# A change to a kernel

A Trainium2 kernel in Tile for eight cores. Each change is traced through the code before it is run; then its result is given, and at the end why.

## The inputs

From the reference program:

~~~python
D_MODEL = 1024
BATCH = 1
SEQ = 256
DEPTH = 2
GRID_W = 64
CTX_LEN = 256
N_EVEN = (DEPTH + 1) // 2
N_ODD = DEPTH // 2
EPS = 1e-6
N_MOD = 6
A_HEADS = 8
A_KV_HEADS = 2
A_GROUP = A_HEADS // A_KV_HEADS
A_HEAD_DIM = 64
ROPE_THETA = 10000.0
Q_BLOCK = 128
B_HEADS = 4
B_DK = 64
B_DV = 128
B_GATE_RANK = 16
B_GATE_TAU = 16.0
B_CHUNK = 64
AB_SIZES = (A_HEADS * A_HEAD_DIM, A_KV_HEADS * A_HEAD_DIM, A_KV_HEADS * A_HEAD_DIM,
            B_HEADS * B_DK, B_HEADS * B_DK, B_HEADS * B_DV, B_HEADS * B_DV,
            B_GATE_RANK, B_GATE_RANK)
AB_WIDTH = sum(AB_SIZES)
AB_OUT = A_HEADS * A_HEAD_DIM + B_HEADS * B_DV
C_HEADS = 16
C_HEAD_DIM = 64
C_WIDTH = C_HEADS * C_HEAD_DIM
NA_ROWS = 8
NA_COLS = 16
D_FF = 3584
N_EXPERTS = 8
TOP_K = 2
kernel_name = 'hybrid_dit_gqa_gla_natten_moe'
_drawn_inputs = setup_float32
def setup_float32(seed: int = 0) -> dict:
    key = jax.random.key(0)
    keys = iter(jax.random.split(key, 40))
    def nrm(shape, s):
        return jax.random.normal(next(keys), shape, jnp.float32) * s
    def gain(shape):
        return 1.0 + nrm(shape, 0.02)
    d = D_MODEL
    return {
        'x': nrm((BATCH, SEQ, d), 1.0),
        'c': nrm((BATCH, d), 1.0),
        'ctx': nrm((BATCH, CTX_LEN, d), 1.0),
        'c_ctx': nrm((d,), 1.0),
        'w_mod': nrm((DEPTH, d, N_MOD * d), 0.5 * d ** -0.5),
        'b_mod': nrm((DEPTH, N_MOD * d), 0.01),
        'g_norm1': gain((DEPTH, d)),
        'g_norm2': gain((DEPTH, d)),
        'w_in_ab': nrm((N_EVEN, d, AB_WIDTH), d ** -0.5),
        'g_q': gain((N_EVEN, A_HEAD_DIM)),
        'g_k': gain((N_EVEN, A_HEAD_DIM)),
        'w_a2_f': nrm((N_EVEN, B_GATE_RANK, B_HEADS * B_DK), B_GATE_RANK ** -0.5),
        'b_a_f': nrm((N_EVEN, B_HEADS * B_DK), 0.1),
        'w_a2_b': nrm((N_EVEN, B_GATE_RANK, B_HEADS * B_DK), B_GATE_RANK ** -0.5),
        'b_a_b': nrm((N_EVEN, B_HEADS * B_DK), 0.1),
        'g_gla': gain((N_EVEN, B_DV)),
        'w_out_ab': nrm((N_EVEN, AB_OUT, d), AB_OUT ** -0.5),
        'w_ff_gate': nrm((N_EVEN, d, D_FF), d ** -0.5),
        'w_ff_up': nrm((N_EVEN, d, D_FF), d ** -0.5),
        'w_ff_down': nrm((N_EVEN, D_FF, d), D_FF ** -0.5),
        'w_in_c': nrm((N_ODD, d, 3 * C_WIDTH), d ** -0.5),
        'rpb_c': nrm((N_ODD, C_HEADS, 2 * NA_ROWS - 1, 2 * NA_COLS - 1), 0.02),
        'w_out_c': nrm((N_ODD, C_WIDTH, d), C_WIDTH ** -0.5),
        'w_router': nrm((N_ODD, d, N_EXPERTS), d ** -0.5),
        'w_moe_gate': nrm((N_ODD, N_EXPERTS, d, D_FF), d ** -0.5),
        'w_moe_up': nrm((N_ODD, N_EXPERTS, d, D_FF), d ** -0.5),
        'w_moe_down': nrm((N_ODD, N_EXPERTS, D_FF, d), D_FF ** -0.5),
        'g_final': gain((d,)),
    }
def setup_float32(seed=0):
    import zlib
    import numpy as np
    out = dict(_drawn_inputs(seed))
    spreads = {}
    factors = {'g_norm1': 4.998,
     'g_norm2': 2.668,
     'g_q': 8.0,
     'g_k': 8.0,
     'b_a_f': 5.122,
     'w_a2_b': 2.733,
     'b_a_b': 5.179,
     'g_gla': 6.938,
     'rpb_c': 50.052,
     'g_final': 9.683}
    for name, (base, spread) in spreads.items():
        noise = np.random.default_rng([zlib.crc32(name.encode()), seed]).standard_normal(out[name].shape)
        drawn = base * np.exp(spread * noise) if base else spread * noise
        out[name] = __import__('jax').numpy.asarray(drawn.astype(out[name].dtype))
    for name, factor in factors.items():
        out[name] = (out[name] * factor).astype(out[name].dtype)
    return out
def setup_inputs():
    return {k: jnp.asarray(v).astype(jnp.bfloat16) for k, v in setup_float32(0).items()}
~~~

## The kernel

This version passes the check below. Parts that the changes do not touch are left out, as marked.

~~~python
import contextlib
import numpy as np
from concourse import mybir
import concourse.bass as bass
BF = mybir.dt.bfloat16
F16 = mybir.dt.float16
F32 = mybir.dt.float32
ACT = mybir.ActivationFunctionType
OP = mybir.AluOpType
AX = mybir.AxisListType
GR = [list(range(8))]
ALL = ("core_a", "core_b", "hbm")
# ... lines 13 to 28 left out
def _const_tables():
    p = np.arange(128)
    same = (p[:, None] // 64) == (p[None, :] // 64)
    ident = np.eye(128)
# ... lines 33 to 36 left out
    str_f = (same & (p[:, None] > p[None, :])) / 16.0
    str_b = (same & (p[:, None] < p[None, :])) / 16.0
    su = (p[:, None] < p[None, :]) * 1.0
    iota = np.broadcast_to(np.arange(512), (128, 512))
    c16 = np.concatenate([rev, tri_f, tri_b, str_f, str_b, su, iota], axis=1).astype(np.float16)
    t = np.arange(256)
    inv = np.power(10000.0, -np.arange(16, dtype=np.float32) / 16)
    ang = np.concatenate([(t // 64)[:, None] * inv, (t % 64)[:, None] * inv], axis=1)
    cos, sin = np.cos(ang), np.sin(ang)
    rope = np.zeros((128, 512), np.float32)
    for d in range(128):
        rope[d, 0:256] = cos[:, d % 64 // 2]
        rope[d, 256:512] = sin[:, d % 64 // 2] * (-1.0 if d % 2 == 0 else 1.0)
    cols = np.arange(64)
    start = np.clip(cols - 8, 0, 48)
    inwin = (cols[None, :] >= start[:, None]) & (cols[None, :] < start[:, None] + 16)
    mask = np.where(inwin, 0.0, -1e30)[63 - (p % 64)]
    return c16, mask.astype(np.float32), ident.astype(np.float16), rope.astype(np.float16)
# ... lines 55 to 61 stand in the diff
    c16_np, c32_np, id_np, rope_np = _const_tables()
    c16_d = nc.inline_tensor(c16_np, name="c16tab")
    c32_d = nc.inline_tensor(c32_np, name="c32tab")
    id_d = nc.inline_tensor(id_np, name="idtab")
    rope_d = nc.inline_tensor(rope_np, name="ropetab")
    strm = [0]
    def coll(out, in_, pat, mode, last=None):
        strm[0] = (strm[0] + 1) % 3
        with tc.collective(replica_groups=GR, shared_outs=[out], sems=1, stream="s%d" % strm[0]) as cc:
            (r,) = cc.sems
            inc = cc.remote_dma_broadcast_einops(out, in_, remote_sem=r, **{mode: pat})
            if last is not None:
                sent(last, cc.last_trigger)
            cc.wait_inc(r, inc, acquire=[out])
    with tc.sbuf_pool(name="keep", bufs=1) as K, tc.psum_pool(name="ps", bufs=8) as PS, contextlib.ExitStack() as late:
        early = contextlib.ExitStack()
        cur = [early.enter_context(tc.sbuf_pool(name="early", bufs=1))]
        def tile(shape, dt, name, tag=None, bufs=1):
            return cur[0].tile(shape, dt, name=name, tag=tag or name, bufs=bufs)
        def ps(name, dt=F32, n=512):
            return PS.tile([128, n], dt, name=name, tag="b")
        def b8(name, dt=F16):
            return tile([128, 4096], dt, name, "b8", 2 if len(slots) == 3 else 1)
# ... lines 85 to 89 left out
        epst = K.tile([128, 2], F32, name="epst")
        V.memset(epst[:, 0:1], EPS)
        V.memset(epst[:, 1:2], EPS / 256.0)
        def rstd(out, in_, scale=1.0, row0=0, e=0, tmp=None):
            n = out.shape[0]
            tmp = out if tmp is None else tmp
            S.activation(tmp, in_, ACT.Ln, bias=epst[row0:row0 + n, e:e + 1], scale=scale)
            return S.activation(out, tmp, ACT.Exp, scale=-0.5)
        ld, lda = SY.dma_start, S.dma_start
        idt = K.tile([128, 128], F16, name="idt")
        rowsA = tile([128, 128], BF, "rowsA")
        rowsB = tile([40, 128], BF, "rowsB")
        lda(out=rowsA[96:104, :], in_=ins["c_ctx"].rearrange("(k i) -> k i", i=128))
        lda(out=rowsA[104:112, :], in_=ins["c"][0].rearrange("(k i) -> k i", i=128))
        slots = [K.tile([128, 11264], BF, name="slot%d" % i) for i in range(3)]
        xt = b8("xt", BF)
        xtv = xt[:].rearrange("p (t d) -> p t d", d=1024)
        def ld_x(t):
            ld(out=xtv[:, t, :], in_=ins["ctx" if t < 2 else "x"][0][128 * (t % 2):128 * (t % 2) + 128, :])
        ld(out=idt[:], in_=id_d[:])
        for t in range(3):
            ld_x(t)
        S.preload_act_table_set(NL)
        pid = SY.partition_id()
        wm0 = tile([128, 8, 256], BF, "wm0", "b4", 2)
        ld(out=wm0[:], in_=ins["w_mod"][0][:, bass.ds(pid * 256, 256)].rearrange("(k p) c -> p k c", p=128))
        ld_x(3)
        lda(out=rowsA[0:96, :], in_=ins["b_mod"].rearrange("l (t i) -> (l t) i", i=128))
        lda(out=rowsB[0:16, :], in_=ins["g_norm1"].rearrange("l (t i) -> (l t) i", i=128))
        lda(out=rowsB[16:32, :], in_=ins["g_norm2"].rearrange("l (t i) -> (l t) i", i=128))
        lda(out=rowsB[32:40, :], in_=ins["g_final"].rearrange("(t i) -> t i", i=128))
        gqk = tile([128, 1], BF, "gqk")
        for j, nm in enumerate(("g_q", "g_k")):
            lda(out=gqk[64 * j:64 * j + 64, :], in_=ins[nm][0].rearrange("(a b) -> a b", b=1))
        whole = contextlib.ExitStack()
        whole.enter_context(tc.manual_schedule(engines={mybir.EngineType.PE}))
        attn = contextlib.ExitStack()
        attn.enter_context(tc.manual_schedule(engines={mybir.EngineType.Activation, mybir.EngineType.DVE}))
        c16 = K.tile([128, 1280], F16, name="c16")
        wab = tile([128, 8, 640], BF, "wab")
        w_in = ins["w_in_ab"][0]
        gates = K.tile([128, 128], BF, name="gates")
        flags = K.tile([128, 64], F32, name="flags")
        held = [0]
        def sent(src, trigger):
            i = held[0]
            held[0] += 1
            p0 = src.start_partition()
            g = flags[p0:p0 + 1, i:i + 1]
            with tc.issue_after(trigger.ins):
                G.tensor_copy(g, src)
            hold(g)
        def hold(src):
            i = held[0]
            held[0] += 1
            p0 = src.start_partition()
            g = gates[p0:p0 + 1, 2 * i:2 * i + (2 if src.dtype == F32 else 1)]
            ld(out=g if src.dtype == BF else g.bitcast(src.dtype), in_=src)
        def ld_in(dst, off, n=64):
            ld(out=wab[:, :, dst:dst + n], in_=w_in[:, bass.ds(off, n)].rearrange("(k p) c -> p k c", p=128))
        ident = idt[:]
        identb = K.tile([128, 128], BF, name="identb")
        V.tensor_copy(identb[:], ident)
        onf = K.tile([128, 128], F16, name="onf")
        V.memset(onf[:], 1.0)
# ... lines 155 to 159 left out
        iv = ident.rearrange("p (i b) -> p i b", b=2)
        sv = swm[:].rearrange("p (i b) -> p i b", b=2)
        G.tensor_copy(sv[:, :, 0], iv[:, :, 1])
        G.tensor_copy(sv[:, :, 1], iv[:, :, 0])
        on128 = K.tile([128, 64], BF, name="on128")
        V.memset(on128[:], 1.0 / 128)
        on1k = K.tile([128, 128], BF, name="on1k")
        V.memset(on1k[:], 1.0 / 1024)
        G.memset(wab[:, :, 544:576], 0.0)
        tpA = ps("tpA", BF)
        PE.transpose(tpA[:, 0:16], rowsA[96:112, :], identb[96:112, 96:112])
        cT = K.tile([128, 8, 2], BF, name="cT")
        sc_ = tile([128, 16], F32, "sc_")
        V.tensor_scalar(sc_[:], tpA[:, 0:16], -80.0, None, OP.max)
        S.activation(sc_[:], sc_[:], ACT.Exp, scale=-1.0)
        S.activation(sc_[:], sc_[:], ACT.Ln, bias=1.0)
        S.activation(sc_[:], sc_[:], ACT.Exp, scale=-1.0)
        V.tensor_tensor(cT[:].rearrange("p k w -> p w k"), sc_[:].rearrange("p (w k) -> p w k", w=2),
                        tpA[:, 0:16].rearrange("p (w k) -> p w k", w=2), OP.mult)
        wx = ps("warm")
        for _ in range(6):
            PE.matmul(wx[:], identb[:], xtv[:, 0, 0:512], start=True, stop=True)
# ... lines 182 to 188 left out
        for t in range(4):
# ... lines 190 to 192 left out
            else:
                V.scalar_tensor_tensor(junk[:], xtv[:, t, :], 1.0, xtv[:, t, :], OP.mult, OP.mult, accum_out=ssx[:, t:t + 1])
        m0 = tile([128, 4], F32, "m0")
        S.copy(m0[:], mp0[:, 0:4])
        e0 = tile([128, 8, 4], F32, "e0")
        coll(e0[:], m0[:], "R p f -> S p R f", "repeat")
# ... lines 199 to 201 left out
        ld(out=wab[:, :, 512:544], in_=w_in[:, 2304:2336].rearrange("(k p) c -> p k c", p=128))
# ... lines 203 to 210 left out
        ld(out=rope[:], in_=rope_d[:])
        ld(out=c16[:], in_=c16_d[:])
        w2 = tile([33, 128], BF, "w2")
        G.memset(w2[:], 0.0)
        ld(out=w2[0:16, 0:64], in_=ins["w_a2_f"][0])
        ld(out=w2[16:32, 64:128], in_=ins["w_a2_b"][0])
        ld(out=w2[32:33, 0:64], in_=ins["b_a_f"][:, :])
        ld(out=w2[32:33, 64:128], in_=ins["b_a_b"][:, :])
        gg = tile([128, 1], BF, "gg")
        ld(out=gg[64:128, :], in_=ins["g_gla"][0].rearrange("(a b) -> a b", b=1))
        c32 = tile([128, 64], F32, "c32")
        ld(out=c32[:], in_=c32_d[:])
        xo = tile([64, 1024], BF, "xo")
        ld(out=xo[0:32, :], in_=ins["ctx"][0][bass.ds(pid * 32, 32), :])
        ld(out=xo[32:64, :], in_=ins["x"][0][bass.ds(pid * 32, 32), :])
        wm1a = slots[0][:, 0:4096]
        ld(out=wm1a.rearrange("p (k c) -> p k c", k=8),
           in_=ins["w_mod"][0][:, bass.ds(pid * 512 + 2048, 512)].rearrange("(k p) c -> p k c", p=128))
        wm1b = slots[1][:, 0:3072]
        ld(out=wm1b.rearrange("p (k c) -> p k c", k=8),
           in_=ins["w_mod"][1][:, bass.ds(pid * 768, 384)].rearrange("(k p) c -> p k c", p=128))
        wm1c = slots[1][:, 3072:6144]
        ld(out=wm1c.rearrange("p (k c) -> p k c", k=8),
           in_=ins["w_mod"][1][:, bass.ds(pid * 768 + 384, 384)].rearrange("(k p) c -> p k c", p=128))
# ... lines 235 to 238 left out
        iota = c16[:, 768:1280]
# ... lines 240 to 247 left out
        mod1 = K.tile([128, 48, 2], F32, name="mod1")
# ... lines 249 to 304 left out
        def warm(n):
            w = ps("warm")
            for _ in range(n):
                PE.matmul(w[:], ident, iota, start=True, stop=True)
# ... lines 309 to 382 left out
        def sm_diag(sm):
            V.reciprocal(sm[:], sm[:])
            dg = tile([128, 128], F16, "dg", "dg", 4)
# ... lines 386 to 497 left out
        def ffn_loads(g, u, d, i):
            gu = slots[i][:, 0:7168].rearrange("p (k c) -> p k c", k=8)
            wd = slots[i][:, 7168:11264].rearrange("p (f d) -> p f d", f=4)
# ... lines 501 to 511 left out
        GATE = {0: ((0, 0, 1), (1, 1, 0)), 1: ((0, 1, 1), (1, 2, 0)), 2: ((0, 2, 1), (1, 3, 0)), 3: ((0, 3, 1),)}
        SLOT = (0, 1, 3, 4, 2, 0, 1, 3)
        ew = {}
        def expert(e):
            gu, wd, todo = ffn_loads(ins["w_moe_gate"][0, e], ins["w_moe_up"][0, e], ins["w_moe_down"][0, e], SLOT[e])
# ... lines 517 to 520 left out
        wo = K.tile([128, 8, 1024], BF, name="wo", tag="wo", bufs=1)
# ... lines 522 to 545 left out
        wr = K.tile([128, 8, 8], BF, name="wr")
        ld(out=wr[:], in_=ins["w_router"][0].rearrange("(k p) e -> p k e", p=128))
        early.close()
        cur[0] = late.enter_context(tc.sbuf_pool(name="late", bufs=1, reuse_waits="tile"))
# ... lines 550 to 574 left out
        def spread(src, name, nseg=2):
            o = K.tile([128, 8, nseg, 32], F16, name=name)
            spl.append(G.tensor_copy(o[:], src.unsqueeze(3).to_broadcast([128, 8, nseg, 32])))
# ... lines 578 to 580 left out
        b11 = spread(mod1[:, 0:8, :], "b11")
        b21 = spread(mod1[:, 24:32, 1:2], "b21", 1)
        with tc.issue_after(spl[-1].ins):
            G.memset(slots[2][0:64, 7168:8192], 0.0)
        def halves(f):
            return [slice(0, 4), slice(4, 8)][f]
        def resid(o, xin, gate, yv):
            V.tensor_tensor(o, yv, gate.unsqueeze(3).to_broadcast(list(o.shape)), OP.mult)
            return V.tensor_tensor(o, o, xin, OP.add)
        def xtile(name, nseg=2):
            return K.tile([128, 8, nseg, 32], F32, name=name, tag="xB" if name in ("x2", "x4") else "xA")
        class Norm:
# ... lines 593 to 596 left out
            def square(self, kk):
                S.activation(self.sq[:, kk, :], self.x[:, kk, self.seg, :], ACT.Square)
            def sums(self, ks):
                if self.ss is None:
                    self.ss = ps("ssn")
                for k in ks:
                    PE.matmul(self.ss[:, 0:32], on1k[:], self.sq[:, k, :], start=k == 0, stop=k == 7)
            def out(self):
                sh = [128, 8, 32]
                h = tile(sh, F16, "hn" + self.hname, "hn", 2)
                V.tensor_tensor(h[:], self.x[:, :, self.seg, :], self.a[:, :, self.seg:self.seg + 1].to_broadcast(sh), OP.mult)
                rs_ = tile([128, 32], F16, "rsn" + self.hname, "rsn", 2)
                rs32 = tile([128, 32], F32, "rsm" + self.hname, "rsm", 2)
                self.last = rstd(rs_[:], self.ss[:, 0:32], tmp=rs32[:])
                o = tile(sh, self.dt, "ho" + self.hname)
                V.tensor_tensor((o if self.b is None else h)[:], h[:], rs_[:].unsqueeze(1).to_broadcast(sh), OP.mult)
                if self.b is not None:
                    V.tensor_tensor(o[:], h[:], self.b[:, :, self.seg, :], OP.add)
# ... lines 615 to 617 left out
        for f in range(2):
            kk = halves(f)
            yp = ps("yp")
            for dd in range(4):
                dt = 4 * f + dd
                for r in range(8):
                    PE.matmul(yp[:, 64 * dd:64 * dd + 64], wo[:, r, 128 * dt:128 * dt + 128], rAv[:, r, 0, :], start=r == 0, stop=r == 7)
            yv = yp[:, 0:256].rearrange("p (k s i) -> p k s i", k=4, s=2)
            for g in ([slice(0, 2)] if f == 0 else [slice(0, 1), slice(1, 2)]):
                resid(x2[:, kk, g, :], xT[:, kk, g, :], mod0[:, 16 + 4 * f:20 + 4 * f, g], yv[:, :, g, :])
            for g in range(2):
                n2[g].square(kk)
        ev = b8("ev")
        evs = [ev[:, 2048 * g:2048 * g + 2048].rearrange("p (r k t) -> p r k t", r=8, k=8) for g in range(2)]
        def gather_tokens(g, h, last=None):
            coll(ev[:, 2048 * g:2048 * g + 2048].rearrange("p (r f) -> p r f", r=8), h[:].rearrange("p k i -> p (k i)"),
                 "R p f -> S p R f", "repeat", last)
        for g in range(2):
            n2[g].sums(range(8))
            h2 = n2[g].out()
            gather_tokens(g, h2, h2[0:1, 0, 0:1] if g else None)
        with tc.issue_after(n2[1].last.ins):
            S.preload_act_table_set("silu_and_others")
        wc = K.tile([128, 8, 384], BF, name="wc", tag="wc")
        for j in range(3):
            ld(out=wc[:, :, 128 * j:128 * j + 128],
               in_=ins["w_in_c"][0][:, bass.ds(pid * 128 + 1024 * j, 128)].rearrange("(k p) c -> p k c", p=128))
# ... lines 645 to 647 left out
        for g in range(2):
            G.memset(act[0:64, g, 0, :], 0.0)
        sg = tile([128, 2, 4, 256], BF, "sg")
        warm(WARM[1])
        def gate_up(g, t):
            gp = ps("gp")
            for k in range(8):
                PE.matmul(gp[:, 0:256], gu0[:, k, 128 * t:128 * t + 128], evs[g][:, :, k, :], start=k == 0, stop=k == 7)
            if t <= 3:
                for h, f, o in GATE[t]:
                    last_silu[0] = S.activation(sg[64 * o:64 * o + 64, g, f, :], gp[64 * h:64 * h + 64, 0:256], ACT.Silu)
            if t == 3:
                last_mult[0] = V.tensor_tensor(act[64:128, g, 0, :], sg[64:128, g, 0, :], gp[64:128, 0:256], OP.mult)
            elif t > 3:
                last_mult[0] = V.tensor_tensor(act[:, g, t - 3, :], sg[:, g, t - 3, :], gp[:, 0:256], OP.mult)
        def ffn_down(g, dts, pT, rp, last=None):
            n = len(dts)
            pv = pT.rearrange("p r (d t) -> p r d t", t=32)
            for i in range(0, n, 2):
                dp = ps("dp")
                for q in range(2):
                    dt = dts[i + q]
                    for f in range(4):
                        PE.matmul(dp[:, 256 * q:256 * q + 256], wd0[:, f, 128 * dt:128 * dt + 128], act[:, g, f, :],
                                  start=f == 0, stop=f == 3)
                (S.copy if i // 2 % 2 else V.tensor_copy)(pv[:, :, i:i + 2, :], dp[:].rearrange("p (d r t) -> p r d t", d=2, r=8))
            coll(rp, pT, "R p S f -> S p R f", "rearrange", last)
        last_silu, last_mult = [None], [None]
# ... lines 676 to 679 left out
        def ffn_sum(g, dts, rp):
            n = 32 * len(dts)
            o = 256 * g + 32 * dts[0]
            for r in range(8):
                PE.matmul(fpb[:, o:o + n], identb[:], rp[:, r, :], start=r == 0, stop=r == 7, skip_group_check=True)
            kk = slice(dts[0], dts[-1] + 1)
            return resid(x3[:, kk, g:g + 1, :], x2[:, kk, g:g + 1, :], mod0[:, 40 + dts[0]:41 + dts[-1], g:g + 1], fpv[:, kk, g:g + 1, :])
        n3 = [Norm(x3, g, a11, b11, "h3%d" % g) for g in range(2)]
        pTs = [tile([128, 2048], BF, "pT", "b4", 2) for g in range(2)]
        rpc = tile([128, 8, 256], BF, "rpc", "rp")
        for t in TILES:
            gate_up(0, t)
        with tc.issue_after(last_mult[0].ins):
            for i in (0, 1, 3, 4):
                V.memset(slots[i][0:64, 7168:8192], 0.0)
            for raw in bias.values():
                V.tensor_tensor(raw[:], raw[:], mb[:].unsqueeze(1).to_broadcast([128, 4, 64]), OP.add)
# ... lines 697 to 701 left out
        for i, t in enumerate(TILES):
            if i > 0:
                gate_up(1, t)
            if i == 5:
                ffn_sum(0, range(8), rpc)
                n3[0].square(slice(0, 8))
        with tc.issue_after(last_silu[0].ins):
            S.preload_act_table_set(NL)
        n3[0].sums(range(8))
        gather_tokens(0, n3[0].out())
        rpl = tile([128, 2048], BF, "rpl", "sg")
        parts = []
        for dts in (range(6), range(6, 8)):
            c = slice(256 * dts[0], 256 * dts[-1] + 256)
            pv, rv = pTs[1][:, c].rearrange("p (r f) -> p r f", r=8), rpl[:, c].rearrange("p (r f) -> p r f", r=8)
            ffn_down(1, dts, pv, rv, pTs[1][0:1, 1536:1537] if dts[0] else None)
            parts.append((dts, rv))
        run(x1, 3)
        x2e = expert(2)
        run(x2e, 0, 1)
        qc = tile([128, 256], F16, "qc")
        kc = tile([128, 512], F16, "kc")
        vT = tile([128, 512], F16, "vT")
        vc = tile([128, 4, 128], F16, "vc")
        def project(c, g, name):
            o = ps(name)
            for k in range(8):
                PE.matmul(o[:, 0:256], wc[:, k, 128 * c:128 * c + 128], evs[g][:, :, k, :], start=k == 0, stop=k == 7)
            return o[:, 0:256]
        def values(g):
            vtp = ps("vtp", F16)
            for t in range(2 * g, 2 * g + 2):
                PE.transpose(vtp[:, 128 * t:128 * t + 128], vT[:, 128 * t:128 * t + 128], ident)
            S.copy(vc[:, 2 * g:2 * g + 2, :].rearrange("p t c -> p (t c)"), vtp[:, 256 * g:256 * g + 256])
        V.tensor_copy(kc[:, 0:256], project(1, 0, "kp0"))
        S.copy(vT[:, 0:256], project(2, 0, "vp0"))
# ... lines 738 to 747 stand in the diff
        for q in range(4):
            ld(out=wo2[:, 2 * q:2 * q + 2, :], in_=ins["w_out_c"][0][256 * q:256 * q + 256, :].rearrange("(r p) d -> p r d", p=128))
        run(x2e, 1)
        scC = []
        for h in range(2):
            for qt in range(2):
                sc = ps("scC")
                PE.matmul(sc[:, 256:512], rev, bias[h, qt][:].rearrange("p r c -> p (r c)"), start=True, stop=False, skip_group_check=True)
                scC.append(sc)
        warm(WARM[3])
        S.activation(qc[:], project(0, 1, "qp"), ACT.Copy, scale=0.125)
        V.tensor_copy(kc[:, 256:512], project(1, 1, "kp1"))
        vp1 = project(2, 1, "vp1")
        for i, sc in enumerate(scC):
            hs = slice(64 * (i // 2), 64 * (i // 2) + 64)
            qt = i % 2
            PE.matmul(sc[:], qc[hs, 128 * qt:128 * qt + 128], kc[hs, :], start=False, stop=True, skip_group_check=True)
        ptc = [tile([128, 4, 256], F16, "ptc", "ptc", 2) for h in range(2)]
        fr = []
        tps_ = []
        def front(i):
            mx = sm_max(scC[i], 512)
            fr.append(sm_exp(scC[i], 512, mx))
        def turn(i):
            tps_.append(sm_turn(fr[i][0], sm_diag(fr[i][1]), 512))
        def put(i):
            sm_put(tps_[i], 512, ptc[i // 2], 128 * (i % 2), S.copy if i % 2 else V.tensor_copy)
        front(0)
        front(1)
        S.copy(vT[:, 256:512], vp1)
# ... lines 778 to 789 left out
        for h in range(2):
            hs = slice(64 * h, 64 * h + 64)
            for j in range(4):
                PE.matmul(oc[hs, 0:256], vc[:, j, hs], ptc[h][:, j, 0:256], start=j == 0, stop=j == 3)
        sC = tile([128, 8, 32], F16, "sC")
        V.tensor_copy(sC[:].rearrange("p r i -> p (r i)"), oc[:, 0:256])
        rC = tile([128, 8, 32], F16, "rC")
        coll(rC[:], sC[:], "R p S f -> S p R f", "rearrange", sC[0:1, 0, 0:1])
        run(expert(3))
        warm(WARM[4])
        x4 = xtile("x4", 1)
        n4 = Norm(x4, 0, a21[:, :, 1:2], b21, "h4")
        for f in range(2):
            kk = halves(f)
            yc = ps("yc")
            for dd in range(4):
                dt = 4 * f + dd
                for r in range(8):
# ... lines 808 to 853 stand in the diff
        sgs = [sgm[:, i, :, :] for i in range(2)]
        for i in range(2):
            G.memset(ams[i][0:64, 0, :], 0.0)
# ... lines 857 to 865 stand in the diff
        cp = ps("cp")
        PE.matmul(cp[:, 0:8], su, msk[:, 0, :], start=True, stop=True)
        PE.matmul(cp[:, 8:16], onf[:], msk[:, 0, :], start=True, stop=False)
# ... lines 869 to 874 stand in the diff
        V.tensor_scalar(regs[:, 0:8], ct[0:1, 16:24], 1.0, None, OP.max)
# ... lines 876 to 890 stand in the diff
        V.tensor_tensor_scan(oin[:], one8[:], ct[:, 16:24], 0.0, OP.mult, OP.add)
        V.tensor_tensor(oin[:], oin[:], ct[:, 16:24], OP.subtract)
        V.tensor_copy(regs[:, 8:16], oin[0:1, :])
        PEe, ACe, DVe = mybir.EngineType.PE, mybir.EngineType.Activation, mybir.EngineType.DVE
        nval = []
        def load_counts(a, b):
            nval.extend(nc.values_load_multi_w_load_instructions(
                regs[0:1, a:b], engines=[PEe, ACe], min_val=1, max_val=256,
                skip_runtime_bounds_check_because="a count of 256 tokens clamped from below to 1")[1])
            for e in range(a, b):
                PE.move_shape([EPE[e]], [[(1, nval[e])]])
                S.move_shape([EAC[e]], [[(1, nval[e])]])
                S.move_shape([EDI[e]], [[(1, nval[e]), (256, 2)]])
# ... lines 904 to 915 stand in the diff
                    PE.matmul(gp[:, 256 * kk:256 * kk + 256].shape_from_register(EPE[e]), ha[:, j, 128 * k:128 * k + 128],
                              ge[:, e, j, :].shape_from_register(EPE[e]), start=j == 0, stop=j == 1)
            S.activation(hgs[e][:, 2 * q:2 * q + 2, :].shape_from_register(EDI[e]),
                         gp[:].rearrange("p (k n) -> p k n", k=2).shape_from_register(EDI[e]), ACT.Copy)
        def gateup(e, i):
            gu, wd = ew[e]
            a, sg = ams[e % 2], sgs[e % 2]
            t = TILES[i]
            n = 7 * e + i
            gp = gus[n % 4][:, 256 * (n // 4 % 2):256 * (n // 4 % 2) + 256]
            for k in range(8):
                PE.matmul(gp.shape_from_register(EPE[e]), gu[:, k, 128 * t:128 * t + 128],
                          hgs[e][:, k, :].shape_from_register(EPE[e]), start=k == 0, stop=k == 7)
            if t <= 3:
                for h, f, o in GATE[t]:
                    last_silu[0] = S.activation(sg[64 * o:64 * o + 64, f, :].shape_from_register(EAC[e]),
                                                gp[64 * h:64 * h + 64, :].shape_from_register(EAC[e]), ACT.Silu)
            if t == 3:
                V.tensor_tensor(a[64:128, 0, :], sg[64:128, 0, :], gp[64:128, :], OP.mult)
            elif t > 3:
                V.tensor_tensor(a[:, t - 3, :], sg[:, t - 3, :], gp, OP.mult)
# ... lines 937 to 943 stand in the diff
                    PE.matmul(dp[:, 256 * dd:256 * dd + 256].shape_from_register(EPE[e]), wd[:, f, 128 * dt:128 * dt + 128],
# ... lines 945 to 965 stand in the diff
                for q in range(4):
                    PE.transpose(tpg[:, 128 * q:128 * q + 128], gw[:, j, 128 * q:128 * q + 128], ident)
                V.tensor_copy(gwT[:, :, :, j, :], tpg[:].rearrange("p (q r i) -> p q r i", q=4, r=8))
        with tc.manual_schedule(engines={ACe, DVe}):
# ... lines 970 to 992 stand in the diff
                    run(expert(e + 5))
                if e == 2:
# ... lines 995 to 1046 stand in the diff
~~~

## The check

Each version is built for the chip and then run in the instruction-level simulator with its race detector on. The run must end, and the outputs must be finite and agree with the reference within bounds. A version can fail by a data race, a semaphore race, a deadlock, NaN or inf, wrong values, a read of memory that it has not written, or a refusal by the build. The simulator fills memory that was never written with NaN and refuses most reads of bytes that still belong to an earlier tile. Tile gives a tile its slot at its first write; tiles of one tag take their slots in the order in which the code first writes them, while other ready work may be reordered; a deadlock over slots is found when the kernel is built. The race detector takes semaphore waits and drains, with what follows from them, as order. Queue order serves between TensorE's matmuls and transposes, except in the row-tile case below; on another engine it does not order a compute instruction's write after an earlier compute instruction's read, whatever the distance. It also counts as data races, when nothing orders them, two engines on one PSUM bank and 32-partition quadrant, reads included; two matmuls from different row tiles of one tiling mode into one bank and quadrant; and two Pool instructions in which different Q7 cores both read or both write the same 16 partitions, the cores being counted from each operand's start partition. A wait on an engine's compute instruction covers its earlier compute instructions. Most reads of SBUF or PSUM bytes last written under another tensor's name are refused, padding included.

## Change 1, to the kernel above

~~~diff
--- before.py
+++ after.py
@@ -55,7 +55,7 @@
 def kernel(tc, ins, outs):
     with tc.manual_schedule(engines={mybir.EngineType.SP}):
         _kernel(tc, ins, outs)
-WARM = (10, 8, 3, 14, 3, 13, 6, 6)
+WARM = (10, 8, 3, 14, 3, 13, 6, 6, 7)
 def _kernel(tc, ins, outs):
     nc = tc.nc
     V, S, G, PE, SY = nc.vector, nc.scalar, nc.gpsimd, nc.tensor, nc.sync
@@ -738,10 +738,10 @@
         for dts, rv in parts:
             ffn_sum(1, dts, rv)
             n3[1].square(slice(dts[0], dts[-1] + 1))
-            n3[1].sums(dts)
             if dts[0] == 0:
                 values(0)
                 warm(WARM[2])
+        n3[1].sums(range(8))
         h3 = n3[1].out()
         gather_tokens(1, h3, h3[0:1, 0, 0:1])
         wo2 = K.tile([128, 8, 1024], BF, name="wo2", tag="wo", bufs=1)
@@ -808,46 +808,45 @@
                     PE.matmul(yc[:, 32 * dd:32 * dd + 32], wo2[:, r, 128 * dt:128 * dt + 128], rC[:, r, :], start=r == 0, stop=r == 7)
             resid(x4[:, kk, :, :], x3[:, kk, 1:2, :], mod1[:, 16 + 4 * f:20 + 4 * f, 1:2], yc[:, 0:128].rearrange("p (k s i) -> p k s i", k=4, s=1))
             n4.square(kk)
-            n4.sums(range(4 * f, 4 * f + 4))
+        n4.sums(range(8))
         h4 = n4.out()
+        with tc.issue_after(n4.last.ins):
+            S.preload_act_table_set("silu_and_others")
+        lp = ps("lp")
+        for k in range(8):
+            PE.matmul(lp[0:32, 0:8], h4[:, k, :], wr[:, k, :], start=k == 0, stop=k == 7)
         tph = ps("tph", F16, 1024)
         for k in range(8):
             PE.transpose(tph[0:32, 128 * k:128 * k + 128], h4[:, k, :], ident)
-        ht = tile([32, 1044], F16, "ht", "tk")
-        S.copy(ht[:, 0:512], tph[0:32, 0:512])
-        V.tensor_copy(ht[:, 512:1024], tph[0:32, 512:1024])
-        ha = K.tile([128, 2, 1044], F16, name="ha", tag="wc")
-        def coll2(outs_, ins_, sync):
-            with tc.collective(replica_groups=GR, shared_outs=[sync], sems=1) as cc:
+        m8 = tile([32, 8], F32, "m8")
+        V.max(m8[:], lp[0:32, 0:8])
+        pay = tile([32, 16], F16, "pay")
+        V.tensor_scalar(pay[:, 0:8], lp[0:32, 0:8], m8[:, 0:1], None, OP.is_ge)
+        V.scalar_tensor_tensor(pay[:, 8:16], lp[0:32, 0:8], m8[:, 1:2], pay[:, 0:8], OP.is_ge, OP.subtract)
+        ht = tile([32, 1026], F16, "ht", "tk")
+        dl = tile([32, 1], F32, "dl")
+        V.tensor_scalar(dl[:], m8[:, 1:2], m8[:, 0:1], -80.0, OP.subtract, OP.max)
+        V.tensor_copy(ht[:, 1024:1025], dl[:])
+        V.tensor_tensor(ht[:, 1025:1026], dl[:], ht[:, 1024:1025], OP.subtract)
+        hts = S.copy(ht[:, 0:512], tph[0:32, 0:512])
+        htl = V.tensor_copy(ht[:, 512:1024], tph[0:32, 512:1024])
+        ha = K.tile([128, 2, 1026], F16, name="ha", tag="wc")
+        pa = tile([128, 2, 16], F16, "pa")
+        def coll2(dst, src, name, last=None):
+            with tc.collective(replica_groups=GR, shared_outs=[dst], sems=1, stream=name) as cc:
                 (r,) = cc.sems
                 inc = 0
-                for o, i in zip(outs_, ins_):
-                    inc += cc.remote_dma_broadcast_einops(o, i, remote_sem=r, repeat="R p f -> S (R p) f")
-                sent(ht[0:1, 1041:1042], cc.last_trigger)
-                cc.wait_inc(r, inc, acquire=[sync])
-        lp = ps("lp")
-        for k in range(8):
-            PE.matmul(lp[0:32, 0:8], h4[:, k, :], wr[:, k, :], start=k == 0, stop=k == 7)
-        lg = tile([32, 8], F32, "lg")
-        V.tensor_copy(lg[:], lp[0:32, 0:8])
-        m8 = tile([32, 8], F32, "m8")
-        V.max(m8[:], lg[:])
-        pay = ht[:, 1024:1044]
-        V.memset(pay[:, 18:20], 0.0)
-        V.tensor_scalar(pay[:, 0:8], lg[:], m8[:, 0:1], None, OP.is_ge)
-        V.scalar_tensor_tensor(pay[:, 8:16], lg[:], m8[:, 1:2], pay[:, 0:8], OP.is_ge, OP.subtract)
-        dl = tile([32, 2], F32, "dl")
-        V.tensor_scalar(dl[:, 0:1], m8[:, 1:2], m8[:, 0:1], None, OP.subtract)
-        dex = S.activation(dl[:, 1:2], dl[:, 0:1], ACT.Exp)
-        V.tensor_scalar(dl[:, 0:1], dl[:, 1:2], 1.0, None, OP.add)
-        V.reciprocal(dl[:, 0:1], dl[:, 0:1])
-        V.tensor_copy(pay[:, 16:17], dl[:, 0:1])
-        payl = V.tensor_tensor(pay[:, 17:18], dl[:, 0:1], dl[:, 1:2], OP.mult)
-        with tc.issue_after(dex.ins):
-            S.preload_act_table_set("silu_and_others")
-        coll2([ha[:, j, :] for j in range(2)], [ht[16 * j:16 * j + 16, :] for j in range(2)], ha[:])
+                for j in range(2):
+                    inc += cc.remote_dma_broadcast_einops(dst[:, j, :], src[16 * j:16 * j + 16, :], remote_sem=r, repeat="R p f -> S (R p) f")
+                trigger = cc.last_trigger
+                if last is not None:
+                    sent(last, trigger)
+                cc.wait_inc(r, inc, acquire=[dst])
+            return trigger
+        coll2(pa[:], pay[:], "s0")
+        trigger = coll2(ha[:], ht[:], "s1", ht[0:1, 512:513])
         run(expert(4))
-        rt = ha[:, :, 1024:1044]
+        rt = pa[:]
         actm = tile([128, 2, 4, 256], BF, "actm", "act")
         sgm = tile([128, 2, 4, 256], BF, "sgm", "sg")
         ams = [actm[:, i, :, :] for i in range(2)]
@@ -857,9 +856,15 @@
             G.memset(sgs[i], 0.0)
         gus = [PS.tile([128, 512], F32, name="gus%d" % i, tag="b") for i in range(4)]
         dps = [PS.tile([128, 512], F32, name="dps%d" % i, tag="b") for i in range(2)]
-        with tc.issue_after(payl.ins):
-            for t_ in gus + dps:
+        with tc.issue_after(htl.ins):
+            for t_ in dps + gus[0:1]:
                 V.memset(t_[:], 0.0)
+        with tc.issue_after(hts.ins):
+            for t_ in gus[1:]:
+                S.copy(t_[:], sgs[0][:, 0:2, :].rearrange("p f n -> p (f n)"))
+        yT = K.tile([128, 8, 768], BF, name="yT", tag="wo", bufs=1)
+        with tc.issue_after(trigger.ins):
+            G.memset(yT[:, :, 256:512], 0.0)
         msk = tile([128, 2, 8], F16, "msk")
         V.tensor_tensor(msk[:], rt[:, :, 0:8], rt[:, :, 8:16], OP.add)
         warm(WARM[5])
@@ -869,6 +874,7 @@
         PE.matmul(cp[:, 8:16], su, msk[:, 1, :], start=False, stop=True)
         PE.matmul(cp[:, 16:24], onf[:], msk[:, 0, :], start=True, stop=False)
         PE.matmul(cp[:, 16:24], onf[:], msk[:, 1, :], start=False, stop=True)
+        warm(WARM[8])
         ct = tile([128, 24], F32, "ct")
         V.tensor_copy(ct[:], cp[:, 0:24])
         regs = tile([1, 16], mybir.dt.int32, "regs")
@@ -876,15 +882,12 @@
         cv = ct[:, 0:16].rearrange("p (j e) -> p j e", j=2)
         pw = tile([128, 2, 8], F32, "pw")
         V.scalar_tensor_tensor(pw[:], cv, 1.0, msk[:], OP.add, OP.mult)
-        V.tensor_scalar(pw[:], pw[:], -1.0, None, OP.add)
         ge = tile([128, 8, 2, 256], BF, "ge", "b8")
         def onehot(e):
             for j in range(2):
-                V.tensor_scalar(ge[:, e, j, :], iota[:, 0:256], pw[:, j, e:e + 1], None, OP.is_equal)
+                V.tensor_scalar(ge[:, e, j, :], iota[:, 0:256], pw[:, j, e:e + 1], -1.0, OP.subtract, OP.is_equal)
         onehot(0)
         onehot(1)
-        wt12 = tile([128, 2, 2], F32, "wt12")
-        V.tensor_copy(wt12[:], rt[:, :, 16:18])
         one8 = tile([128, 8], F32, "one8")
         G.memset(one8[:], 1.0)
         oin = tile([128, 8], F32, "oin")
@@ -904,12 +907,11 @@
         EPE = [PE.shape_register(e) for e in range(8)]
         EAC = [S.shape_register(e) for e in range(8)]
         EDI = [S.shape_register(8 + e) for e in range(8)]
-        yT = K.tile([128, 8, 768], BF, name="yT", tag="wo", bufs=1)
         hgs = [None] * 8
         def gather(e, q):
             if q == 0:
                 hgs[e] = tile([128, 8, 256], BF, "hg", "b4", 2)
-            gp = ps("gp")
+            gp = dps[q] if e == 0 and q < 2 else ps("gp")
             for kk in range(2):
                 k = 2 * q + kk
                 for j in range(2):
@@ -937,7 +939,7 @@
         def down(e, q):
             gu, wd = ew[e]
             a = ams[e % 2]
-            dp = dps[q % 2] if e < 7 else (dps + gus[2:])[q]
+            dp = dps[q % 2]
             for dd in range(2):
                 dt = 2 * q + dd
                 for f in range(4):
@@ -945,21 +947,65 @@
                               a[:, f, :].shape_from_register(EPE[e]), start=f == 0, stop=f == 3)
             (S.copy if q % 2 else V.tensor_copy)(yT[:, 2 * q:2 * q + 2, bass.ds(oval[e], 256)], dp[:].rearrange("p (k n) -> p k n", k=2))
         gwT = tile([128, 4, 8, 2, 16], F16, "gwT")
+        w7 = tile([128, 256], BF, "w7")
+        def by_token(out, j):
+            return out.rearrange("p (r j i) -> p j r i", r=8, j=2)[:, j, :, :]
         def scatter_weights():
+            th = tile([128, 2, 1], F32, "th")
+            V.tensor_tensor(th[:], ha[:, :, 1024:1025], ha[:, :, 1025:1026], OP.add)
+            S.activation(th[:], th[:], ACT.Tanh, scale=0.5)
+            wt12 = tile([128, 2, 2], F32, "wt12")
+            V.tensor_scalar(wt12[:, :, 0:1], th[:], -0.5, 0.5, OP.mult, OP.add)
+            V.tensor_scalar(wt12[:, :, 1:2], th[:], 0.5, 0.5, OP.mult, OP.add)
             sl = tile([128, 2, 8], F32, "sl")
-            V.tensor_tensor(sl[:], cv, oin[:].unsqueeze(1).to_broadcast([128, 2, 8]), OP.add)
+            V.scalar_tensor_tensor(sl[:], cv, 1.0, oin[:].unsqueeze(1).to_broadcast([128, 2, 8]), OP.add, OP.add)
             s12 = tile([128, 2, 2], F32, "s12")
-            slm = tile([128, 2, 2, 8], F32, "slm")
+            slm = tile([128, 2, 2, 7], F32, "slm")
             for c in range(2):
-                V.tensor_tensor(slm[:, c, :, :], sl[:], rt[:, :, 8 * c:8 * c + 8], OP.mult)
+                V.tensor_tensor(slm[:, c, :, :], sl[:, :, 0:7], rt[:, :, 8 * c:8 * c + 7], OP.mult)
             V.reduce_sum(s12[:], slm[:], axis=AX.X)
+            V.tensor_scalar(s12[:], s12[:], -1.0, None, OP.add)
             gw = tile([128, 2, 512], F16, "gw", "ptc", 2)
             gw2 = tile([128, 2, 512], F16, "gw2", "ptc", 2)
             for j in range(2):
                 V.tensor_scalar(gw[:, j, :], iota, s12[:, 0, j:j + 1], wt12[:, j, 0:1], OP.is_equal, OP.mult)
                 V.tensor_scalar(gw2[:, j, :], iota, s12[:, 1, j:j + 1], wt12[:, j, 1:2], OP.is_equal, OP.mult)
             G.tensor_tensor(gw[:], gw[:], gw2[:], OP.add)
+            c7 = tile([128, 2], F32, "c7")
+            V.tensor_tensor(c7[:], rt[:, :, 7], wt12[:, :, 0], OP.mult)
+            d7 = tile([128, 2], F32, "d7")
+            V.tensor_tensor(d7[:], rt[:, :, 15], wt12[:, :, 1], OP.mult)
+            V.tensor_tensor(c7[:], c7[:], d7[:], OP.add)
+            wp = ps("gp")
+            for j in range(2):
+                dg = tile([128, 128], F16, "dg", "dg", 4)
+                V.tensor_scalar(dg[:], ident, c7[:, j:j + 1], None, OP.mult)
+                PE.matmul(by_token(wp[:, 0:256], j), onf[:], dg[:], start=True, stop=True)
+            V.tensor_copy(w7[:], wp[:, 0:256])
             return gw
+        def all_tokens(q):
+            if q == 0:
+                hgs[7] = tile([128, 8, 256], BF, "hg", "b4", 2)
+            gp = ps("gp")
+            for kk in range(2):
+                for j in range(2):
+                    PE.matmul(by_token(gp[:, 256 * kk:256 * kk + 256], j), ha[:, j, 128 * (2 * q + kk):128 * (2 * q + kk) + 128], ident, start=True, stop=True)
+            S.copy(hgs[7][:, 2 * q:2 * q + 2, :].rearrange("p k n -> p (k n)"), gp[:])
+        def gateup7(t):
+            gu, wd = ew[7]
+            a, sg = ams[1], sgs[1]
+            gp = gus[t % 4][:, 256 * (t // 4):256 * (t // 4) + 256]
+            for k in range(8):
+                PE.matmul(gp, gu[:, k, 128 * t:128 * t + 128], hgs[7][:, k, :], start=k == 0, stop=k == 7)
+            if t <= 3:
+                for h, f, o in GATE[t]:
+                    last_silu[0] = S.activation(sg[64 * o:64 * o + 64, f, :], gp[64 * h:64 * h + 64, :], ACT.Silu)
+                p = slice(64, 128) if t == 0 else slice(0, 128)
+                V.tensor_tensor(sg[p, t, :], sg[p, t, :], w7[p, :], OP.mult)
+            if t == 3:
+                V.tensor_tensor(a[64:128, 0, :], sg[64:128, 0, :], gp[64:128, :], OP.mult)
+            elif t > 3:
+                V.tensor_tensor(a[:, t - 3, :], sg[:, t - 3, :], gp, OP.mult)
         def scatter_turn(gw):
             for j in range(2):
                 tpg = ps("tpg", F16)
@@ -970,23 +1016,25 @@
             load_counts(0, 2)
             for q in range(4):
                 gather(0, q)
-            for q in range(4):
-                gather(1, q)
-            load_counts(2, 8)
+            for i in range(7):
+                gateup(0, i)
+                if i < 4:
+                    gather(1, i)
+            load_counts(2, 7)
             _, oval = nc.values_load_multi_w_load_instructions(
-                regs[0:1, 8:16], engines=[DVe, ACe], min_val=0, max_val=512,
+                regs[0:1, 8:15], engines=[DVe, ACe], min_val=0, max_val=512,
                 skip_runtime_bounds_check_because="a prefix sum of counts whose total is 512")
             onehot(2)
-            for i in range(7):
-                gateup(0, i)
-            for e in range(8):
+            for e in range(7):
                 for i in range(7):
-                    if e + 1 < 8:
+                    if e + 1 < 7:
                         gateup(e + 1, i)
-                    if i == 3 and e + 3 < 8:
+                    if i == 3 and e + 3 < 7:
                         onehot(e + 3)
-                    if i < 4 and e + 2 < 8:
+                    if i < 4 and e + 2 < 7:
                         gather(e + 2, i)
+                    if i < 4 and e == 5:
+                        all_tokens(i)
                     if i % 2 == 0:
                         down(e, i // 2)
                 if e + 5 < 8:
@@ -995,52 +1043,67 @@
                     gw = scatter_weights()
                 if e == 4:
                     scatter_turn(gw)
+            yS = tile([128, 4, 1024], BF, "yS", "b8")
+            for q in range(4):
+                tq = ps("tq", BF, 1024)
+                for dt in range(8):
+                    PE.transpose(tq[:, 128 * dt:128 * dt + 128], yT[:, dt, 128 * q:128 * q + 128], identb[:])
+                S.copy(yS[:, q, 0:512], tq[:, 0:512])
+                V.tensor_copy(yS[:, q, 512:1024], tq[:, 512:1024])
+            gateup7(0)
+            yas = []
+            for j in range(4):
+                ya = PS.tile([128, 2, 256], F32, name="ya", tag="b")
+                for q in range(4):
+                    for dd in range(2):
+                        dt = 2 * j + dd
+                        PE.matmul(ya[:, dd, :], yS[:, q, 128 * dt:128 * dt + 128], gwT[:, q, :, :, :].rearrange("p r j i -> p (r j i)"),
+                                  start=q == 0 and dd == 0, stop=False, skip_group_check=True)
+                yas.append(ya)
+            for t in range(1, 7):
+                gateup7(t)
+            pM = tile([128, 2048], BF, "pM", "b4", 2)
+            rM = tile([128, 2048], BF, "rM", "rp")
+            parts = []
+            for dts in (range(6), range(6, 8)):
+                c = slice(256 * dts[0], 256 * dts[-1] + 256)
+                pv, rv = pM[:, c].rearrange("p (r f) -> p r f", r=8), rM[:, c].rearrange("p (r f) -> p r f", r=8)
+                for i, j in enumerate(range(dts[0] // 2, dts[-1] // 2 + 1)):
+                    for dd in range(2):
+                        dt = 2 * j + dd
+                        for f in range(4):
+                            PE.matmul(yas[j][:, dd, :], ew[7][1][:, f, 128 * dt:128 * dt + 128], ams[1][:, f, :],
+                                      start=False, stop=f == 3, skip_group_check=True)
+                    (S.copy if j % 2 else V.tensor_copy)(pv.rearrange("p r (d t) -> p d r t", t=32)[:, 2 * i:2 * i + 2, :, :],
+                                                         yas[j][:].rearrange("p d (r t) -> p d r t", r=8))
+                parts.append((dts, rv))
+                coll(rv, pv, "R p S f -> S p R f", "rearrange")
         with tc.issue_after(last_silu[0].ins):
             S.preload_act_table_set(NL)
-        yS = tile([128, 4, 1024], BF, "yS", "b8")
-        for q in range(4):
-            tq = ps("tq", BF, 1024)
-            for dt in range(8):
-                PE.transpose(tq[:, 128 * dt:128 * dt + 128], yT[:, dt, 128 * q:128 * q + 128], identb[:])
-            S.copy(yS[:, q, 0:512], tq[:, 0:512])
-            V.tensor_copy(yS[:, q, 512:1024], tq[:, 512:1024])
-        rMs = []
-        for f2 in range(2):
-            pM = tile([128, 8, 4, 32], BF, "pM%d" % f2, "ptc", 2)
-            for j in range(2):
-                ya = PS.tile([128, 2, 256], F32, name="ya", tag="b")
-                for dd in range(2):
-                    dt = 4 * f2 + 2 * j + dd
-                    for q in range(4):
-                        PE.matmul(ya[:, dd, :], yS[:, q, 128 * dt:128 * dt + 128], gwT[:, q, :, :, :].rearrange("p r j i -> p (r j i)"),
-                                  start=q == 0, stop=q == 3)
-                (S.copy if j % 2 else V.tensor_copy)(pM[:, :, 2 * j:2 * j + 2, :].rearrange("p r d t -> p d r t"),
-                                                     ya[:].rearrange("p d (r t) -> p d r t", r=8))
-            rM = tile([128, 8, 128], BF, "rM%d" % f2, "rp" if f2 else "sg")
-            coll(rM[:], pM[:].rearrange("p r d t -> p r (d t)"), "R p S f -> S p R f", "rearrange")
-            rMs.append(rM)
         warm(WARM[6])
         x5 = xtile("x5", 1)
         n5 = Norm(x5, 0, gT[:, 32:40].unsqueeze(2), None, "o5", BF)
-        for f in range(2):
-            kk = halves(f)
+        for dts, rv in parts:
+            n = 32 * len(dts)
+            kk = slice(dts[0], dts[-1] + 1)
             fm = ps("fm")
             for r in range(8):
-                PE.matmul(fm[:, 0:128], identb[:], rMs[f][:, r, :], start=r == 0, stop=r == 7)
-            resid(x5[:, kk, :, :], x4[:, kk, :, :], mod1[:, 40 + 4 * f:44 + 4 * f, 1:2], fm[:, 0:128].rearrange("p (k s i) -> p k s i", k=4, s=1))
+                PE.matmul(fm[:, 0:n], identb[:], rv[:, r, :], start=r == 0, stop=r == 7)
+            resid(x5[:, kk, :, :], x4[:, kk, :, :], mod1[:, 40 + dts[0]:41 + dts[-1], 1:2], fm[:, 0:n].rearrange("p (k s i) -> p k s i", s=1, i=32))
             n5.square(kk)
-            n5.sums(range(4 * f, 4 * f + 4))
+        n5.sums(range(8))
         o5 = n5.out()
         og = K.tile([32, 8, 1024], BF, name="og", tag="wo", bufs=1)
         of = tile([32, 1024], BF, "of", "tk")
+        ov = outs[0][0].rearrange("(r p) d -> p r d", p=32)
         for f in range(2):
             cs = slice(512 * f, 512 * f + 512)
             tf = ps("tf", BF)
             for k in range(4):
                 PE.transpose(tf[0:32, 128 * k:128 * k + 128], o5[:, 4 * f + k, :], identb[:])
-            (S.copy if f else V.tensor_copy)(of[:, cs], tf[0:32, :])
-        coll(og[:], of[:], "R p f -> S p R f", "repeat")
-        ov = outs[0][0].rearrange("(r p) d -> p r d", p=32)
+            V.tensor_copy(of[:, cs], tf[0:32, :])
+            coll(og[:, :, cs], of[:, cs], "R p f -> S p R f", "repeat")
         for f in range(2):
-            (ld, lda)[f](out=ov[:, 4 * f:4 * f + 4, :], in_=og[:, 4 * f:4 * f + 4, :])
+            cs = slice(512 * f, 512 * f + 512)
+            (ld, lda)[f](out=ov[:, :, cs], in_=og[:, :, cs])
         whole.close()
~~~

### Trace

1. Hunks in order.
 - `WARM` gains a ninth entry, 7.
 - `n3[1].sums` and `n4.sums` run once over `range(8)` after the loop.
 - Router block: `lp` before `tph`; payload `pay` [32,16] is sent apart from `ht` [32,1026]; `coll2` runs twice, streams "s0" and "s1", into `pa` and `ha`.
 - `gus`/`dps` initialisation is split between V and S; `yT` moves up, with a Pool memset of columns 256:512.
 - `pw` keeps the +1; one-hot subtracts 1.
 - `gather(0, 0..1)` uses `dps`; `down` uses only `dps`.
 - Expert 7 goes dense: `all_tokens`, `gateup7`, `w7`; the scatter covers experts 0 to 6.
 - Tail: `ya` x4 accumulates scatter plus expert 7; `pM`/`rM` move to tags b4/rp; the final gather is in halves.

2. Sums. `start=k == 0, stop=k == 7` over k 0..7 into `self.ss[:, 0:32]`: one group. In the n3[1] loop the squares of 0:6 and 6:8 precede the call. It closes.

3. Router. `V.max(m8[:], lp[0:32, 0:8])` has one PSUM input. In `V.scalar_tensor_tensor(pay[:, 8:16], lp.., m8[:, 1:2], pay[:, 0:8], OP.is_ge, OP.subtract)` there is one PSUM tensor and one SBUF tensor. Result: (l>=second) minus (l>=first), the second choice. `dl` = max(m2-m1, -80); column 1024 holds its fp16 rounding and 1025 the remainder. All of `ht` 0..1025 is written. Tag "tk" holds `ht` and later `of`, sequential lifetimes.

4. `tph[0:32, ...]` is [128,1024] fp16, 2048 bytes, one bank. `hts` (S) reads 0:512 and `htl` (V) reads 512:1024 of that bank and quadrant. Can they collide? Tile serialises two engines on one bank within a tensor, and the removed code had the same pair.

5. `coll2(pa[:], pay[:], "s0")`: each j sends `src[16*j:16*j+16, :]` as (R p) f, 8×16 = 128 rows. `sent(ht[0:1, 512:513], trigger)` for the second only. Does reuse of `pay` or `pa` matter? `pay` has its own tag. `flags`/`gates` indices: `held` rises in both `sent` and `hold`; one `sent` takes two. Calls to `sent` stay the same count here (one in old `coll2`, one now). `ht[0:1,512:513]` is fp16, a flag cell is F32 and its gate spans two BF columns. Width unchanged.

6. PSUM initialisation. `t_ in dps + gus[0:1]` by V after `htl`, `gus[1:]` by S from `sgs[0][:, 0:2, :]`, 512 columns. `sgs[0]` is zeroed by `G.memset(sgs[i], 0.0)` just before, so the copied values are zeros. F32 output to PSUM is legal. Slots: `gus` 4 plus `dps` 2 leave 2 of 8 banks. `cp`, `warm`, `gp` and later tiles rotate over 2. Banks previously held `lp`, `tph`, `ssn`; their readers precede.
 - Tags first written in code order: `dps` and `gus` tiles are allocated from tag "b". tile() calls order gus0..3, dps0..1, while first writes come dps0, dps1, gus0, gus1.. . Slot goes at first write, and the code order of writes is what counts.

7. `yT` [128,8,768] BF tag "wo", 12288 bytes, within wo's 16384. Its first write is `G.memset(yT[:, :, 256:512], 0.0)`, after `wo2`'s last reader (the `yc` matmuls), well before. `issue_after(trigger.ins)` needs the trigger on Pool: `sent` uses the same construct with `G.tensor_copy`. Which region does the tail read? `yT[:, dt, 128*q...]`, q 0..3, columns 0:512. Are 0:256 and 256:512 always written? Expert 0 starts at oval 0, 256 columns: 0:256 written. Each `down` writes 256 columns at `oval[e]`; the last, e=6, at n0+..+n5. Counts of experts 0..6 total T = 512 - n7; columns beyond oval[6]+256 below 512 keep the memset zeros. Max `oval[6]`+256 ≤ 768. Covered.

8. Garbage columns. `dp` holds stale data beyond `nval[e]`: `dps` columns beyond hold memset zeros or products of an earlier expert's `down`. `gp = dps[q] if e == 0 and q < 2`: these write hidden values, finite. A later expert's `down` overwrites its first columns. For T<512 the tail columns T..511 hold finite junk, and `gwT` is zero there, since slots of real tokens are below T. Finite times zero is zero. `gus` beyond n: finite zeros or older values. `hgs` columns beyond n are not read, as `shape_from_register` limits matmuls. `sg`/`a` beyond n: `V.tensor_tensor(a[:, t - 3, :], sg.., gp)` reads all 256 of `sg`, zeroed by Pool or older. Finite.

9. Clamped empties. `regs[:, 0:8]` is clamped to 1 while `oin` uses raw counts. An expert with zero tokens writes at its offset and the next expert overwrites. If the last experts are empty, the column holds junk weighted zero. `load_counts(2, 7)` gives `nval` length 7; uses of `nval[e]` and `oval[e]` reach e=6. `EPE[7]` is never set and never used, because `gateup`/`down` run for e<7 and `gather(e+2)` with e+2<7.

10. Loop order. `gateup(0, i)` uses `ew[0]`; `gather(1, i)` after. gather(1,·) and gateup(0,·) both need loaded counts 0 and 1: `load_counts(0, 2)`. `hg` tag b4 has 2 slots: hgs[0], hgs[1], hgs[2] at e=0 while hgs[1] is read and hgs[0] is done (gateup(0) all issued earlier). hgs[7] is written at e=5, i<4, while `gateup(6, i)` reads hgs[6]; hgs[5]'s gateups ended at e=4. Slot free. At e=5 `gather(7)` is skipped (7<7 false), so no clash.
 - `onehot(e+3)` covers 3..6; 0, 1, 2 precede.

11. `dps` order in the first trips: gather(0,0) writes `dps[0]`, S reads with `EDI[0]`; then gather(0,1) `dps[1]`. The next `dps` write is `down(0,0)`. The S read is tracked by Tile. `dps` tiles are [128,512], so `gp[:, 256*kk:...]` fits.

12. Weights. The weight of the second choice is sigmoid(dl) = 0.5+0.5·tanh(dl/2); first 0.5-0.5·tanh. `wt12` columns 0 and 1 match. `ACT.Tanh` sits within attention to table sets: active is "silu_and_others". Whether Tanh is in that set is not stated; the Trainium skill says cheap functions fill every set and that the compiler puts a load before any activation needing one. Values therefore hold. `c` indexing: `rt[:, :, 8*c:8*c+7]` drops expert 7; `sl` = cv+1+oin, zero if the choice is expert 7, then -1 gives s12=-1, matching no iota. Good. `V.reduce_sum(s12[:], slm[:])` over 7, output [128,2,2] as c,j; `s12[:, 0, j:j+1]` agrees.

13. `w7`: `c7` [128,2] per token j. `rt[:, :, 7]` is a [128,2] view, `wt12[:, :, 0]` likewise. `dg` = diag(c7); onf.T @ dg broadcasts c7[n] over all partitions at column n, n=r·16+i. `by_token(...)` places token r,j,i at 32r+16j+i: 256 = 8·2·16, moving order r then i matches p = r·16+i. `all_tokens` uses `ha[:, j, k block]` as stationary and `ident` as moving: out[d, token]. Consistent. Start flags: j=0's `start=True` clears the bank bits, j=1's `start=True` clears again; nothing accumulates, data stays. Correct. The `dg` tag has 4 buffers and the same shape. `ha` is F16 with F16 ident.

14. `gateup7`: `sg[p, t, :]` for t=0 only lanes 64:128: GATE[0] writes f=0, o=1 (64:128) and f=1, o=0 (0:64). Gate 1 writes f=1,o=1. So at t=1 f=1 is whole, t=2 f=2, t=3 f=3. Weighting at t=1,2,3 is complete. Is each f weighted before use? `t == 3` uses f=0; t=4 uses f=1. Good. `a[0:64, 0, :]` remains zero from the memset of `ams[1]`; `wd` rows there come from the slot. `gus[t % 4][:, 256*(t//4):...]`: t=0..6, start flags at t=4 clear `gus[0]`'s bits, columns 0:256 already complete. `ams[1]`, `sgs[1]` were used by e=5: `down(5)` precedes.
 - TILES order is unseen; GATE needs 0 and 1 before 4, 1 and 2 before 5, 2 and 3 before 6, and range(1,7) is ascending.

15. `yas`: four `ya` tags "b" alive at once beyond `gus` 4 and `dps` 2 would be ten. `dps` are last read by `down(6,3)`, `gus` by `gateup7(6)`. Slots: 8 = 4 gus + 2 dps + 2 free. At the tail the four `tq` take free slots; `dps` release after their last accessor, `down(6, 3)`, before the tail. So 4 banks hold the four `ya`, after `tq`'s copies. `gateup7(1..6)` uses `gus`, no new slots. Does any other bank need appear? `fm`, `ssn`, `tf` come after `gus` release. `run(...)` with no unseen PSUM here; no deadlock.

16. `start=q == 0 and dd == 0`: first matmul q=0,dd=0 clears the whole bank; q=0,dd=1 without start finds clear bits and overwrites. Then q=1..3 accumulate, and expert 7 later adds with `start=False`. `gus` are other banks. `stop` does nothing for these `ya` matmuls, all with `skip_group_check=True`. Correct sums: scatter (weights in gwT) plus down of weighted activations.

17. `yS` tag "b8" (1 buffer after slots): `ge` last read by `gather(6)` at e=4; `yS` follows. `pM` "b4": slots hold hgs[6] and hgs[7]; hgs[6] done, so hgs[5..7] rotate: free. `rM` "rp" follows `rpc`. Its writes come from remote cores: is the receiver's `rpc` free? Peers send only after the earlier router collectives, which need this core's payload, which came after `ffn_sum(0)` here read `rpc`. Order follows by data through x3, x4, h4.
 - `ha`'s remote writes land on tag "wc", formerly read by `project(2, 1)` matmuls. Peers send `ht` after `rC`, which needs this core's `sC`, fed by those projections. `pa` is its own tag, first write remote; if its bytes belonged to a released early tile, the same chain serves only old readers. `og` on "wo": `yT` reads precede `pM`'s send, which peers need before `of`.

18. The first `coll` of `rM` is without `last`. Source `pM` is not rewritten afterwards. The final `coll(og[:, :, cs], of[:, cs])`, two streams: `of` is not rewritten. Output DMAs on SP and ACT cover disjoint columns. `og[:, :, cs]` as `shared_outs` slices of one tile: `rpl` slices did likewise in `parts`.
 - Does the remote write to `og` half 0 precede all of a peer's `yT` readers? The sender has received both `rM` parts (n5 needs all eight k), so every peer finished `yS`.

19. The `manual_schedule` block for ACT and DVE now encloses the tail: order in code. V waits on PE only for earlier matmuls; S copies of `tq` precede. `scatter_weights` at e=2 uses `S.activation(Tanh)` and `ha`, already received by gather. The first `coll`'s wait sits inside the manual block; its waiter is not shown as ACT or DVE, and PE continues with part two, which needs no `rM`. No cycle.

20. Space. The late pool gains `pa`, `pay`, `w7` and small tiles, under 1 KiB; `ha` shrinks; no total can be formed. Race candidates: two Pool memsets, `sgs`, then `yT`, `one8`, all from partition 0 or 64; `G.memset(ams[i][0:64...])` and `G.memset(sgs[i])` write different bytes. Pool's cores both writing the same 16 partitions is meant for differing cores; starts are 0 here.

21. No fault stands. The riskiest access is the four-bank `ya` accumulation held open across `gateup7`; it closes by `start=q == 0 and dd == 0` and by `down` using only `dps`. Remaining doubt: the remote write into `pa` and the stream names of `coll2`. The forecast is a pass.

Verdict before the run: it passes the check (chance of passing: 70 in 100).

### Result

The version passed the check.

## Why change 1 passed

A near version produced NaN or inf:

~~~text
concourse.bass_interp.WorkerFailure: Worker process crashed during simulation: 1 (exit code 1), 2 (exit code 1), 5 (exit code 1), 6 (exit code 1), 7 (exit code 1)
Worker 1 raised bass_rust.NonfiniteError: pay_1612 has 1 nan elements, 0.3125%
(The other workers' errors are in this exception's `raised`, and on stderr.)
~~~

From that version to this one:

~~~diff
--- before.py
+++ after.py
@@ -821,14 +821,16 @@
         m8 = tile([32, 8], F32, "m8")
         V.max(m8[:], lp[0:32, 0:8])
-        pay = tile([32, 20], F16, "pay")
-        G.memset(pay[:, 18:20], 0.0)
+        pay = tile([32, 16], F16, "pay")
         V.tensor_scalar(pay[:, 0:8], lp[0:32, 0:8], m8[:, 0:1], None, OP.is_ge)
         V.scalar_tensor_tensor(pay[:, 8:16], lp[0:32, 0:8], m8[:, 1:2], pay[:, 0:8], OP.is_ge, OP.subtract)
-        V.tensor_scalar(pay[:, 16:18].bitcast(F32), m8[:, 1:2], m8[:, 0:1], None, OP.subtract)
-        ht = tile([32, 1024], F16, "ht", "tk")
+        ht = tile([32, 1026], F16, "ht", "tk")
+        dl = tile([32, 1], F32, "dl")
+        V.tensor_scalar(dl[:], m8[:, 1:2], m8[:, 0:1], -80.0, OP.subtract, OP.max)
+        V.tensor_copy(ht[:, 1024:1025], dl[:])
+        V.tensor_tensor(ht[:, 1025:1026], dl[:], ht[:, 1024:1025], OP.subtract)
         hts = S.copy(ht[:, 0:512], tph[0:32, 0:512])
         htl = V.tensor_copy(ht[:, 512:1024], tph[0:32, 512:1024])
-        ha = K.tile([128, 2, 1024], F16, name="ha", tag="wc")
-        pa = tile([128, 2, 20], F16, "pa")
+        ha = K.tile([128, 2, 1026], F16, name="ha", tag="wc")
+        pa = tile([128, 2, 16], F16, "pa")
         def coll2(dst, src, name, last=None):
             with tc.collective(replica_groups=GR, shared_outs=[dst], sems=1, stream=name) as cc:
@@ -951,5 +953,6 @@
         def scatter_weights():
             th = tile([128, 2, 1], F32, "th")
-            S.activation(th[:], rt[:, :, 16:18].bitcast(F32), ACT.Tanh, scale=0.5)
+            V.tensor_tensor(th[:], ha[:, :, 1024:1025], ha[:, :, 1025:1026], OP.add)
+            S.activation(th[:], th[:], ACT.Tanh, scale=0.5)
             wt12 = tile([128, 2, 2], F32, "wt12")
             V.tensor_scalar(wt12[:, :, 0:1], th[:], -0.5, 0.5, OP.mult, OP.add)
~~~

The place to break is how the router logit difference crosses cores in an fp16 payload. The near version wrote an fp32 result through `pay[:, 16:18].bitcast(F32)`, so two fp16 columns held raw halves of an fp32 word. The low half is arbitrary mantissa bits; where its five fp16 exponent bits are all ones and its fraction is nonzero, it reads as an fp16 NaN. The message fits: one NaN is 0.3125% of 320 elements, and `src[16 * j:16 * j + 16, :]` of the 20-column `pay` is 16 × 20 = 320, so the check likely fell on a source being sent. Five of eight workers are named, as data-dependent bits would give.

The passing version sends values instead of bits. `V.tensor_scalar(dl[:], m8[:, 1:2], m8[:, 0:1], -80.0, OP.subtract, OP.max)` keeps `dl` between -80 and 0. `V.tensor_copy(ht[:, 1024:1025], dl[:])` stores its fp16 rounding, and column 1025 the remainder; both are finite. `V.tensor_tensor(th[:], ha[:, :, 1024:1025], ha[:, :, 1025:1026], OP.add)` rebuilds the floored difference in fp32, to within the remainder's own fp16 rounding.

The deciding rule is that the elements of an operand are judged in the dtype of the view through which it is read; the send reads `src[16 * j:16 * j + 16, :]` with no bitcast, so as fp16, which the message's count fits. A same-dtype DMA is a plain memcpy, so the near version's bits would probably arrive intact on a chip; not run.

The trace in hindsight. The forecast was right. Step 3 came nearest: it noted the fp16 rounding, the remainder and the -80 floor, but never asked whether what is sent is finite as fp16; step 21 named the `ya` accumulation instead.

Step 20's "all from partition 0 or 64" is loose: the memsets it lists all start at partition 0, as its own last clause says. Step 19's "its waiter is not shown" supposes a waiter: by default `cc.wait_inc` executes nothing and holds no engine, and this core's later accesses to the acquired buffer wait. Nor does the manual block enclose the whole tail: it ends before `warm(WARM[6])`.

Step 17's conclusion on `rpc` holds, but its path "through x3, x4, h4" does not: `ffn_sum(0, range(8), rpc)` writes segment 0 of `x3`, and `x4` reads `x3[:, kk, 1:2, :]`. The data path runs through `gather_tokens(0, n3[0].out())`, the projections of `evs[0]` and the attention that feeds `rC`.

Step 12 left open whether Tanh is in the active table set; step 14 noted that the `TILES` order is unseen, but `gateup7` does not use it; step 20 formed no space total. The pass settles, for the simulator, the doubts about the remote write into `pa` and the streams of `coll2`.

To carry over. When a change packs fp32 data into an fp16 tile that is sent between cores through an fp16 view, check that every fp16 element is finite as fp16; the rounding of a value bounded within fp16's range and its fp16 remainder are, raw halves through a bitcast need not be.
